# A change to a kernel

A Trainium2 kernel in Tile. Each change is traced through the code before it is run; then its result is given, and at the end why.

## The inputs

From the reference program:

~~~python
D_MODEL = 1024
BATCH = 1
SEQ = 128
DEPTH = 1
DEC_BATCH = 1
DEC_SEQ = 512
PAST_LEN = 256
GRID_W = 64
POS_BASE = 10000.0
EPS = 1e-6
HG_HEADS = 4
HG_DK = 128
HG_DV = 128
HG_WIDTH = HG_HEADS * HG_DV
HG_CHUNK = 16
SG_GROUPS = 4
SG_WIDTH = 512
SG_GROUP_DIM = SG_WIDTH // SG_GROUPS
SG_CHUNK = 128
POOL_WINDOWS = (2, 4, 8, 16)
POOL_WIDTH = 512
POOL_GROUP_DIM = POOL_WIDTH // len(POOL_WINDOWS)
N_BRANCH = 3
IN_COLS = 5 * HG_WIDTH + 2 * SG_WIDTH + POOL_WIDTH + N_BRANCH * D_MODEL
D_FF = 2816
CONV_WIDTH = 3
N_MOD = 6
kernel_name = "hybrid_hgrn2_sgmlp_pool_diffusion_step"
_drawn_inputs = setup_inputs
def setup_inputs(seed: int = 0) -> dict:
    key = jax.random.key(seed)
    ks = jax.random.split(key, 32)
    f32 = jnp.float32
    nrm = lambda k, shape, s: jax.random.normal(k, shape, f32) * s
    D = D_MODEL
    return {
        'x_prompt': nrm(ks[0], (BATCH, SEQ, D), 1.0),
        'x_sample': nrm(ks[1], (DEC_BATCH, DEC_SEQ, D), 1.0),
        'c': nrm(ks[2], (DEC_BATCH, D), 1.0),
        'state_hgrn': nrm(ks[3], (DEC_BATCH, DEPTH, 2, HG_HEADS, HG_DK, HG_DV), 0.5),
        'c_ctx': nrm(ks[4], (D,), 1.0),
        'norm_mix': 1.0 + nrm(ks[5], (DEPTH, D), 0.05),
        'norm_ffn': 1.0 + nrm(ks[6], (DEPTH, D), 0.05),
        'w_ada': nrm(ks[7], (DEPTH, D, N_MOD * D), 0.5 * D ** -0.5),
        'b_ada': nrm(ks[8], (DEPTH, N_MOD * D), 0.02),
        'w_in': nrm(ks[9], (DEPTH, D, IN_COLS), D ** -0.5),
        'lb_logits': nrm(ks[10], (DEPTH, 2, HG_WIDTH), 0.5),
        'hg_norm': 1.0 + nrm(ks[11], (DEPTH, HG_DV), 0.05),
        'w_branch_hg': nrm(ks[12], (DEPTH, HG_WIDTH, D), HG_WIDTH ** -0.5),
        'w_branch_sg': nrm(ks[13], (DEPTH, SG_WIDTH, D), SG_WIDTH ** -0.5),
        'w_branch_pool': nrm(ks[14], (DEPTH, POOL_WIDTH, D), POOL_WIDTH ** -0.5),
        'w_out': nrm(ks[15], (DEPTH, D, D), D ** -0.5),
        'sg_norm': 1.0 + nrm(ks[16], (DEPTH, SG_WIDTH), 0.05),
        'sg_w': nrm(ks[17], (DEPTH, SG_GROUPS, SG_CHUNK, SG_CHUNK), SG_CHUNK ** -0.5),
        'sg_b': 1.0 + nrm(ks[18], (DEPTH, SG_GROUPS, SG_CHUNK), 0.1),
        'pool_w': nrm(ks[19], (DEPTH, len(POOL_WINDOWS), POOL_GROUP_DIM, POOL_GROUP_DIM), POOL_GROUP_DIM ** -0.5),
        'pool_scale': 1.0 + nrm(ks[20], (DEPTH, POOL_WIDTH), 0.1),
        'ffn_up': nrm(ks[21], (DEPTH, D, 2 * D_FF), D ** -0.5),
        'ffn_conv_w': nrm(ks[22], (DEPTH, CONV_WIDTH, 2 * D_FF), CONV_WIDTH ** -0.5),
        'ffn_conv_b': nrm(ks[23], (DEPTH, 2 * D_FF), 0.02),
        'ffn_down': nrm(ks[24], (DEPTH, D_FF, D), D_FF ** -0.5),
        'final_norm': 1.0 + nrm(ks[25], (D,), 0.05),
    }
def setup_inputs(seed=0):
    import zlib
    import numpy as np
    out = dict(_drawn_inputs(seed))
    spreads = {}
    factors = {'state_hgrn': 25.202,
     'norm_ffn': 4.078,
     'hg_norm': 8.0,
     'sg_norm': 8.0,
     'sg_b': 5.271,
     'pool_scale': 4.014,
     'ffn_conv_b': 8.0}
    for name, (base, spread) in spreads.items():
        noise = np.random.default_rng([zlib.crc32(name.encode()), seed]).standard_normal(out[name].shape)
        drawn = base * np.exp(spread * noise) if base else spread * noise
        out[name] = __import__('jax').numpy.asarray(drawn.astype(out[name].dtype))
    for name, factor in factors.items():
        out[name] = (out[name] * factor).astype(out[name].dtype)
    return out
~~~

## The kernel

This version passes the check below. Parts that the changes do not touch are left out, as marked.

~~~python
from contextlib import ExitStack
import numpy as np
import concourse.bass as bass
import concourse.tile as tile
from concourse import mybir
from concourse._compat import with_exitstack
F32 = mybir.dt.float32
F32R = mybir.dt.float32r
I32 = mybir.dt.int32
AF = mybir.ActivationFunctionType
ALU = mybir.AluOpType
PSUM = bass.MemoryType.PSUM
P = 128
D = 1024
KD = D // P
TS, TP = 512, 128
T = TS + TP
NT = T // P
HALF = T // 2
GAP = 4
TF = T + GAP
H = HALF
DFF = 2816
NFF = DFF // P
HK = KD // 2
WBUFS = 9
NH = 4
# ... lines 28 to 31 left out
OFF_Q, OFF_FF, OFF_FB, OFF_ZI, OFF_ZG, OFF_ZU, OFF_ZV, OFF_ZP, OFF_GATE = (
    0, 512, 1024, 1536, 2048, 2560, 3072, 3584, 4096)
LEVELS = (1, 2, 4, 8, 16, 32, 64)
B = 32
SMALL = 5
# ... lines 37 to 50 left out
def block_kernel(ctx: ExitStack, tc, x_prompt, x_sample, state, w_ada, w_in, w_bhg, w_bsg,
# ... lines 52 to 56 left out
    def pool(stack, name, bufs=1, space=None, side="left"):
        kw = {"side": side}
        if space is not None:
            kw = {"space": space}
        return stack.enter_context(tc.tile_pool(name=name, bufs=bufs, reuse_waits="tile", **kw))
# ... lines 62 to 67 left out
    dram = ctx.enter_context(tc.tile_pool(name="dram", bufs=1, space=bass.MemoryType.DRAM))
# ... lines 69 to 99 left out
    def wraw(parts, nk, pl=None, bufs=4):
        raw = (pl or wpool).tile([P, 1024], F32, tag="raw", name="raw", bufs=bufs)
        n = sum(src.shape[-1] for _, src in parts)
        dst = raw[:, 0:nk * n].rearrange("p (a b) -> p a b", a=nk)
        for c0, src in parts:
            nc.sync.dma_start(dst[:, :, c0:c0 + src.shape[-1]], src)
        return dst
    def wpair(raw):
        nk, n = raw.shape[1:]
        return tuple(wpool.tile([P, 1024], F32R, tag="w", name=name, bufs=WBUFS)[:, 0:nk * n]
                     .rearrange("p (a b) -> p a b", a=nk) for name in ("wh", "wl"))
    def wsplit(raw):
        ws = wpair(raw)
# ... lines 113 to 116 left out
    def cols_unit(w, c0, nk=KD):
        return (w, ((c0, P),), 0, nk)
    def rows_unit(w, n, q):
        return (w, ((n * 512, 512),), 2 * q, 2)
    def unit_parts(u):
        w, spans, k0, nk = u
        at, parts = 0, []
        for c0, n in spans:
            parts.append((at, w[k0 * P:(k0 + nk) * P, c0:c0 + n].rearrange("(k p) c -> p k c", p=P)))
            at += n
        return parts
# ... lines 128 to 142 left out
    def unit(u, ahead=2):
        fetch(1)
        got, ws = fetched.pop(0)
        assert got[1:] == u[1:] and got[0] is u[0]
        fetch(ahead)
        return ws
    def mm3(out, ws, xs, first, last, more=False):
        (wh, wl), (xh, xl) = ws, xs
        nc.tensor.matmul(out, lhsT=wh, rhs=xh, start=first, stop=False, skip_group_check=more)
        nc.tensor.matmul(out, lhsT=wh, rhs=xl, start=False, stop=False, skip_group_check=more)
        nc.tensor.matmul(out, lhsT=wl, rhs=xh, start=False, stop=last, skip_group_check=more)
    now, due = [0], []
    def later(n, fn):
        at = now[0] + n
        i = sum(d <= at for d, _ in due)
        due.insert(i, (at, fn))
    def tick():
        now[0] += 1
        while due and due[0][0] <= now[0]:
            due.pop(0)[1]()
# ... lines 163 to 165 left out
    def features(ps, ws, xs, spans, nk=KD):
        for i, (a, b) in spans:
            for k in range(nk):
                mm3(ps[:, i, 0:b - a], ws(k) if callable(ws) else tuple(w[:, k, :] for w in ws),
                    tuple(x[:, k, a:b] for x in xs), k == 0, k == nk - 1)
                if k % 2 == 1:
                    tick()
    def tokens(w, n, xs, tile_, done, ahead=True):
        ws = [unit(rows_unit(w, n, q), 0) for q in range(4)]
# ... lines 175 to 210 left out
    def ada(raw, k0, ps, mixed=True):
        nk, n = raw.shape[1:]
        for k in range(nk):
            w = raw[:, k, :].rearrange("p (a g c) -> p g a c" if mixed else "p (g a c) -> p g a c", g=4, c=32)
            for g in range(4):
                tile_ = slice(32 * g, 32 * g + 32)
                nc.tensor.matmul(ps[tile_, 0:n // 4], lhsT=cs[:, k0 + k, :], rhs=w[:, g], start=(k0 + k == 0),
                                 stop=(k0 + k == KD - 1), tile_position=(0, 32 * g))
    sc1, sh1, sc2, sh2 = (keep.tile([P, KD, 2], F32, name=n) for n in ("sc1", "sh1", "sc2", "sh2"))
    b1 = keep.tile([P, 48], F32, name="b1")
    def per_feature(ps, n):
        tr = small.tile([P, 256], F32, tag="tr", name="tr", bufs=2)
        nc.vector.transpose(tr[:, 0:n * 32], ps[:, 0:n * 32])
        return tr[:, 0:n * 32].rearrange("p (a c) -> p a c", c=32)[:, :, 0:2]
    def wide(a):
        return a.rearrange("p (k v) -> p k v", v=1).to_broadcast([P, a.shape[-1], 2])
    def set_shift(sh, base, j, t):
        n = t.shape[1]
        nc.vector.tensor_tensor(sh[:, j:j + n, :], t, wide(par("b_ada", base * KD + j, n)), op=ALU.add)
    def set_scale(sc, base, gain, j, t):
        n = t.shape[1]
        jj = base * KD + j
        nc.vector.tensor_tensor(sc[:, j:j + n, :], t, wide(b1[:, jj:jj + n]), op=ALU.add)
        nc.vector.tensor_tensor(sc[:, j:j + n, :], sc[:, j:j + n, :], wide(par(gain, j, n)), op=ALU.mult)
    gscr = dram.tile([2, 2, D], F32, name="gscr")
# ... lines 236 to 241 left out
    ZS = ((0, (0, HALF)), (1, (HALF, T)))
    hx = (hpool.tile([P, KD, T], F32R, name="h1h"), hpool.tile([P, KD, T], F32R, name="h1l"))
# ... lines 244 to 246 left out
    def modulate1(k, between=lambda: None):
# ... lines 248 to 251 left out
        for v, a, b in ((0, 0, TS), (1, TS, T))[k == 0:]:
            nc.scalar.activation(full[:, a:b], xnT[:, k, a:b], AF.Identity,
                                 bias=sh1[:, k, v:v + 1], scale=sc1[:, k, v:v + 1])
        nc.scalar.activation(hx[0][:, k, :], full, AF.Copy)
        between()
        nc.vector.tensor_tensor(hx[1][:, k, :], full, hx[0][:, k, :].bitcast(F32), op=ALU.subtract)
    rs, xns, pts = {}, {}, {}
    def positions(i):
        nc.vector.tensor_tensor(xts[i][:, 0:512], xts[i][:, 0:512], pps[i][:], op=ALU.add)
        nc.vector.tensor_tensor(xts[i][:, 512:], xts[i][:, 512:], ctab[:], op=ALU.add)
    def factor(i):
# ... lines 263 to 265 left out
        rsqrt_mean(rs[i][:], ss[:], D)
    def scaled(i):
        xns[i] = spool.tile([P, D], F32, tag="xn", name="xn", bufs=3)
# ... lines 269 to 273 left out
    def transposed1(i, halves=(0, 1)):
        for hf in halves:
            copy = (nc.scalar.copy, nc.vector.tensor_copy)[hf]
            copy(xnT[:, hf * 4:hf * 4 + 4, i * P:(i + 1) * P], pts[i][hf][:])
    def conditioning():
        csig = keep.tile([P, 16], F32, name="csig")
        nc.scalar.activation(csig[:], par("c", 0, 16), AF.Sigmoid)
        nc.vector.tensor_tensor(cs[:, :, 0:2], par("c", 0, 16).rearrange("p (k v) -> p k v", v=2),
                                csig[:].rearrange("p (k v) -> p k v", v=2), op=ALU.mult)
        nc.vector.tensor_scalar(b1[:], par("b_ada", 0, 48), 1.0, None, op0=ALU.add)
    def mod1():
        for k in range(KD):
            ps = psB.tile([P, 64], F32, tag="ada", name="ps_ada", bufs=2)
            for half in range(2):
                ada(araw.pop(0), 4 * half, ps)
                if half == 1:
                    t = per_feature(ps, 2)
                    set_shift(sh1, 0, k, t[:, 0:1, :])
                    set_scale(sc1, 1, "norm_mix", k, t[:, 1:2, :])
                    if k:
                        modulate1(k)
                yield
    mods = mod1()
    with tc.manual_schedule(engines={mybir.EngineType.Activation, mybir.EngineType.DVE, mybir.EngineType.Pool}):
        nc.scalar.activation(rowsr[:], rows_[:], AF.Copy)
# ... lines 299 to 320 left out
        next(mods)
# ... lines 322 to 325 left out
        next(mods)
        transpose1(4)
        wh, wl = wpair(wzv[0])
        ws = wh, wl
        nc.scalar.activation(wh, wzv[0], AF.Copy)
# ... lines 331 to 335 left out
        next(mods)
        next(mods)
    zv_ps = {i: psA.tile([P, 512], F32, tag="zv", name=f"zv{i}", bufs=6) for i in range(5)}
    for k in range(KD):
# ... lines 340 to 349 left out
        for i in range(NT):
            tok = slice(i * P, (i + 1) * P)
            if k:
                mm3(zv_ps[i][:], tuple(x[:, k, tok] for x in hx), tuple(w[:, k % 2, :] for w in ws), False, k == KD - 1)
            elif i == 0:
                for x, w in ((0, 0), (0, 1), (1, 0)):
                    for r in range(NT):
                        nc.tensor.matmul(zv_ps[r][:], lhsT=hx[x][:, k, r * P:(r + 1) * P], rhs=ws[w][:, k % 2, :],
                                         start=(x + w == 0), stop=False)
            if i == 1:
                next(mods, None)
                next(mods, None)
    lb = keep.tile([P, 8], F32, name="lb")
    lb1 = keep.tile([P, 8], F32, name="lb1")
    tc.keep_in_program_order(nc.vector.tensor_tensor(lbe[:], par("lb", 0, 8), par("lb", 0, 8), op=ALU.subtract))
    nc.gpsimd.memset(lbr[:], float(np.e))
# ... lines 366 to 368 left out
    nc.vector.tensor_tensor(lb[:], lbe[:], lbe[:], op=ALU.subtract)
    nc.vector.tensor_scalar(lb1[:], lb[:], -1.0, 1.0, op0=ALU.mult, op1=ALU.add)
# ... lines 371 to 379 left out
    zk = pool(zst, "zk", side="right")
    def store_v(i, ps):
        vt = zk.tile([P, T], F32, tag="u", name="v", bufs=7)[:, 0:512]
        nc.scalar.activation(vt, ps, AF.Copy)
        nc.sync.dma_start(vscr[:, i, :], vt)
    zi_ps = [psA.tile([P, 512], F32, tag="zv", name="zi", bufs=6) for i in range(NT)]
    for q in range(4):
        ws = unit(rows_unit(w_in, OFF_ZI // 512, q), min(2, 3 - q))
        for k in (2 * q, 2 * q + 1):
            for i in range(NT):
                mm3(zi_ps[i][:], tuple(x[:, k, i * P:(i + 1) * P] for x in hx), tuple(w[:, k % 2, :] for w in ws),
# ... lines 391 to 395 left out
    ps_px = pool(zps, "ps_px", bufs=1, space=PSUM)
    ps_q = pool(zps, "ps_q", bufs=5, space=PSUM)
    def px_tile(name="px"):
        return ps_px.tile([P, 2, 512], F32, tag="px", name=name)
    def q_tile():
        return ps_q.tile([P, 512], F32, tag="q", name="q")[:, 0:HALF]
    def halves(ap):
        return ap.rearrange("p (h c) -> p h c", h=2)
    x11, x12, x21, x22 = (xnT[:, a:a + HK, c:c + HALF] for a in (0, HK) for c in (0, HALF))
    zq1, zq2, zt3 = (tuple(zk.tile([P, HK, HALF], F32R, name=name + part) for part in "hl")
                     for name in ("zq1", "zq2", "zt3"))
    zq4 = tuple(x[:, 0:HK, HALF:] for x in hx)
# ... lines 408 to 417 left out
    z11, z21, z22 = (tuple(x[:, a:a + HK, c:c + HALF] for x in hx) for a, c in ((0, 0), (HK, 0), (HK, HALF)))
    merged = mpool.tile([P, KD, T], F32, tag="m", name="merged")
    sgw = zk.tile([P, NH, P], F32, tag="sgw", name="sgw", bufs=1)
    nc.sync.dma_start(sgw[:], sg_wT)
    sgb = zk.tile([P, NH, P], F32, tag="sgb", name="sgb", bufs=1)
    nc.sync.dma_start(sgb[:], sg_b)
    edge = zk.tile([P, 4, 2, 8], F32, name="edge")
    nc.sync.dma_start(edge[:], edge_c)
    def branch_operand(pl, name):
        return (pl.tile([P, NH, T], F32R, tag="oh", name=name + "h", bufs=1),
                pl.tile([P, NH, T], F32R, tag="ol", name=name + "l", bufs=1))
    osg = branch_operand(zk, "osg")
    zpairs = iter([OFF_ZU, OFF_ZU + 2 * P] + [OFF_GATE + D + j * P for j in range(0, KD, 2)]
                  + [OFF_ZP + 2 * P, OFF_GATE + 2 * D, OFF_ZP]
                  + [OFF_GATE + 2 * D + j * P for j in range(2, KD, 2)])
    def pair_forms():
        c0 = next(zpairs, None)
        if c0 is None:
            yield None
        raws = [wraw(unit_parts(cols_unit(w_in, c)), KD) for c in (c0, c0 + P)]
        a11, a12, a21, a22 = (half_of(r, n) for r in raws for n in range(2))
        sm = zk.tile([P, HK * P], F32, tag="s", name="s", bufs=1)[:].rearrange("p (k c) -> p k c", k=HK)
        nc.vector.tensor_tensor(sm, a21, a22, op=ALU.add)
        nc.vector.tensor_tensor(a21, a21, a11, op=ALU.add)
        f = {}
        def put(ws, *names):
            for n, name in enumerate(names):
                f[name] = tuple(half_of(w, n) for w in ws)
        put(wsplit(raws[0]), "A11", "A12")
        nc.vector.tensor_tensor(a11, a11, sm, op=ALU.add)
        nc.vector.tensor_tensor(a12, a12, a11, op=ALU.add)
        ws = wpool.tile([P, 1024], F32R, tag="w", name="ws", bufs=WBUFS)[:].rearrange("p (k c) -> p k c", k=KD)
# ... lines 450 to 452 left out
        yield f
        put(wsplit(raws[1]), "w", "A22")
        yield f
    pending = []
    def z_pair(done, extra=()):
        f = made.pop()
        extra = list(extra) + [lambda: None] * 2
        def product(bank, what, xs, first=False):
            for k in range(HK):
                mm3(bank, tuple(w[:, k, :] for w in f[what]), tuple(x[:, k, :] for x in xs),
                    first and k == 0, k == HK - 1, not first)
                if k % 2 == 1:
                    tick()
        a, b = q_tile(), q_tile()
        product(a, "A11", z11, True)
        product(b, "A12", z21, True)
        while pending:
            pending.pop(0)()
        g0, g1 = (zk.tile([P, T], F32, tag="u", name="z", bufs=7) for _ in range(2))
        ev = [zk.tile([P, HALF], F32, tag="ev", name="ev", bufs=3)[:] for _ in range(3)]
        nc.scalar.activation(ev[0], a, AF.Copy)
        c = q_tile()
        product(c, "s", zq1, True)
        forms = pair_forms()
        nc.scalar.activation(ev[1], c, AF.Copy)
        nc.vector.tensor_tensor(g0[:, 0:HALF], b, ev[0], op=ALU.add)
        product(a, "t", zq2)
        nc.scalar.activation(ev[2], a, AF.Copy)
        following = next(forms)
        extra[0]()
        product(c, "u", z22)
        if following:
            next(forms)
            made.append(following)
        nc.vector.tensor_tensor(g0[:, HALF:], c, ev[2], op=ALU.add)
        product(a, "w", zt3)
        nc.vector.tensor_tensor(g1[:, HALF:], a, ev[1], op=ALU.add)
        done(0, g0)
        extra[1]()
        def rest():
            product(a, "A22", zq4)
            done(1, g1, a)
        pending.append(rest)
    def activated(func):
        def done(n, g, a=None):
            if n == 0:
                nc.scalar.activation(g[:], g[:], func)
            else:
                nc.scalar.activation(g[:, HALF:], g[:, HALF:], func, scale=-1.0)
                nc.scalar.activation(g[:, 0:HALF], a, func, scale=-1.0)
        return done
    def spatial(g, u):
        px = px_tile()[:].rearrange("p a (b c) -> p (a b) c", c=P)
        for i in range(NT):
            nc.tensor.matmul(px[:, i, :], lhsT=vsg[:, i, g * P:(g + 1) * P], rhs=sgw[:, g, :], start=True, stop=True)
        mix = zk.tile([P, T], F32, tag="u", name="mix", bufs=7)[:].rearrange("p (a b) -> p a b", a=NT)
        bias = sgb[:, g:g + 1, :].to_broadcast([P, NT, P])
        nc.vector.scalar_tensor_tensor(mix, px[:, 0:NT, :], par("sg_norm", g), bias, op0=ALU.mult, op1=ALU.add)
        mixf = mix.rearrange("p a b -> p (a b)")
        nc.vector.tensor_tensor(mixf, mixf, u[:], op=ALU.mult)
        split(osg[0][:, g, :], osg[1][:, g, :], mixf)
# ... lines 514 to 558 stand in the diff
            nc.tensor.matmul(px[:, h, to:to + n], lhsT=pw[:, g, :], rhs=pooled[:, z0:z0 + n], start=True, stop=True)
        nc.scalar.activation(halves(opl[0][:, g, :]), px[:, :, 0:HALF], AF.Copy, scale=par("pool_scale", g))
        nc.vector.scalar_tensor_tensor(halves(opl[1][:, g, :]), px[:, :, 0:HALF], par("pool_scale", g),
                                       halves(opl[0][:, g, :].bitcast(F32)), op0=ALU.mult, op1=ALU.subtract)
    scratch_ = []
    def pooling(g, z):
        w = WINDOWS[g]
        if not scratch_:
            a = wide_scratch("pooling")
            scratch_.extend(a[:, n * ZW:(n + 1) * ZW] for n in range(4))
        zp, *ws = scratch_[g % 2], scratch_[2], scratch_[3]
        for a, b in ((0, ZA), (ZA + TS, ZB), (ZB + TP, ZW)):
            nc.vector.memset(zp[:, a:b], 0.0)
        for sign, src, a, b in z:
            nc.scalar.activation(zp[:, a + ZA:b + ZA] if b <= TS else zp[:, a + ZB - TS:b + ZB - TS], src, AF.Copy,
                                 scale=sign)
        s = zp
        lo, hi = 0, ZW
        m = 1
        while m < w:
# ... lines 579 to 581 left out
            nc.vector.tensor_tensor(s2[:, lo:hi], s[:, lo - a:hi - a], s[:, lo + b:hi + b], op=ALU.add)
            s = s2
            m *= 2
        e = w // 2
        for r, c0 in ((0, ZA), (1, ZA + TS - e)):
            step = ZB - ZA if r == 0 else ZB + TP - ZA - TS
            a = s
            view = bass.AP(a.tensor, a.offset + c0, [list(a.ap[0]), [step, 2], [1, e]])
            nc.vector.tensor_tensor(view, view, edge[:, g:g + 1, r, 0:e].to_broadcast([P, 2, e]), op=ALU.mult)
        for z0, n in ((ZA, TS), (ZB, TP)):
            nc.vector.scalar_tensor_tensor(zp[:, z0:z0 + n], s[:, z0:z0 + n], 1.0 / w, zp[:, z0:z0 + n],
                                           op0=ALU.mult, op1=ALU.subtract)
        later(8, lambda: pool_out(g, zp))
    ready = []
    def branch_weights(w_b, j):
        raw = wraw(unit_parts(cols_unit(w_b, j * P, NH)), NH)
        both = zk.tile([P, 2 * NH, P], F32R, tag="wb", name="wb", bufs=2)
        split(both[:, 0:NH, :], both[:, NH:, :], raw)
# ... lines 600 to 606 stand in the diff
            g, m = halves(gates[n][:]), merged[:, j + n, :]
            if j + n in apart:
                for i, (a, b) in ZS:
                    ps = q_tile()
                    for k in range(NH):
                        mm3(ps, tuple(w[:, k, :] for w in ws), tuple(x[:, k, a:b] for x in o), k == 0, k == NH - 1)
                    nc.vector.tensor_tensor(halves(m)[:, i, :] if first else g[:, i, :], ps, g[:, i, :], op=ALU.mult)
            else:
                ps = px_tile()
                features(ps, ws, o, ZS, NH)
                nc.vector.tensor_tensor(halves(m) if first else g, ps[:, :, 0:HALF], g, op=ALU.mult)
            if not first:
                nc.vector.tensor_tensor(m, m, gates[n][:], op=ALU.add)
        if j == 0:
            branch_weights(w_b, 0)
        return [lambda n=n: columns(n) for n in range(2)]
    sigmoid = activated(AF.Sigmoid)
    def gate_pair(extra):
        gates = []
        def done(n, g, a=None):
            gates.append(g)
# ... lines 628 to 634 stand in the diff
    def pool_pair(g0, extra):
        def pool_done(n, g, a=None):
            parts = [(-1.0, a, 0, HALF)] if n else [(1.0, g[:, 0:HALF], 0, HALF)]
            parts += [((1.0, -1.0)[n], g[:, x:y], x, y) for x, y in ((HALF, TS), (TS, T))]
            pooling(g0 + n, parts)
        z_pair(pool_done, extra)
    pool_pair(2, extra)
# ... lines 642 to 650 stand in the diff
        extra = extra[2:]
    extra += products(KD - 2, w_bpool, opl, gates[KD - 2], False, (KD - 2,))
    while pending:
        pending.pop(0)()
    for n in range(2):
        nc.sync.dma_start(zq4[n].bitcast(F32), qscr[:, n])
    for f in extra:
        f()
    drain()
    zps.close()
    zst.close()
    ogst = ExitStack()
    og = pool(ogst, "og")
    oh = (og.tile([P, NH, T], F32R, name="ohgh"), og.tile([P, NH, T], F32R, name="ohgl"))
    hzst = ExitStack()
    hz = pool(hzst, "hz", side="right")
    hz.tile([P, 16], F32, name="space")
    hst = ExitStack()
    hp = pool(hst, "hp", side="right")
    masks = hp.tile([P, SMALL, B], I32, name="masks")
    nc.sync.dma_start(masks[:], masks_c)
    same = hp.tile([P, B], F32, name="same")
# ... lines 673 to 689 stand in the diff
        q = hz.tile([P, T], F32, tag="q", name="q", bufs=1)
        tot = hz.tile([P, 2, T], F32, tag="tot", name="tot", bufs=2)
        xk = hz.tile([P, 2, T], F32, tag="xk", name="xk", bufs=2)
# ... lines 693 to 715 stand in the diff
        sf = [hp.tile([P, P], F32, tag=f"sf{c}", name=f"sf{c}") for c in range(4)]
        sb = [hp.tile([P, P], F32, tag=f"sb{c}", name=f"sb{c}") for c in range(4)]
        nc.sync.dma_start(sf[0][:], state[0, 0, 0, h])
        nc.sync.dma_start(sb[3][:], state[0, 0, 1, h])
        xq = hp.tile([P, 2, T], F32, tag="xq", name="xq")
        nc.vector.tensor_tensor(xq[:], tot[:], q[:].rearrange("p (a t) -> p a t", a=1).to_broadcast([P, 2, T]),
                                op=ALU.mult)
        kd = hp.tile([P, T], F32, tag="kd", name="kd", bufs=2)
        nc.vector.tensor_tensor(kd[:], xk[:, 0, :], xk[:, 1, :], op=ALU.add)
        def scores(px, ck, rhs, to):
            for i in range(NT):
                for g in range(P // B):
# ... lines 728 to 739 stand in the diff
            ck = hp.tile([P, T], F32, tag="kd", name="ck", bufs=2)
            nc.scalar.activation(ck[:].rearrange("p (b s m) -> p b s m", s=2, m=m), level_view(xk, 0, T, m), AF.Copy)
            kv = level_view(xk, 0, T, m)
# ... lines 743 to 749 stand in the diff
                scores(px, ck, lambda i, g: level_view(xq, i * P + g // 2 * 2 * B, 2 * B, m),
                       lambda g: slice(g // 2 * 2 * B, (g // 2 + 1) * 2 * B))
            else:
                scores(px, ck, lambda i, g: xq[:, 1 - g // 2, i * P + (1 - g // 2) * 2 * B:i * P + (2 - g // 2) * 2 * B],
                       lambda g: slice((1 - g // 2) * 2 * B, (2 - g // 2) * 2 * B))
                nc.scalar.activation(at[:], px[:, 0:NT, :], AF.Copy)
                for g in range(P // B):
                    rows = slice(g * B, (g + 1) * B)
                    nc.scalar.activation(at[rows, :, rows], near[rows, :, :], AF.Copy)
# ... lines 759 to 765 stand in the diff
            ev, od = (bass.AP(a.tensor, a.offset + o, [list(a.ap[0]), [2, 2 * x]]) for o in (0, 1))
            nc.vector.tensor_tensor(t2[:, 0:2 * x], ev, od, op=ALU.mult)
            tot = t2
# ... lines 769 to 783 stand in the diff
                for c in range(3):
                    nc.vector.scalar_tensor_tensor(sf[c + 1][:], sf[c][:], tot[:, NT + c:NT + c + 1], pu[:, c, :],
                                                   op0=ALU.mult, op1=ALU.add)
            else:
                for c in (3, 2, 1):
                    nc.vector.scalar_tensor_tensor(sb[c - 1][:], sb[c][:], tot[:, c:c + 1], pu[:, c - 1, :],
                                                   op0=ALU.mult, op1=ALU.add)
            ns = hp.tile([P, P], F32, tag="ns", name="ns", bufs=2)
            nc.scalar.activation(ns[:], pu[:, 3, :], AF.Copy)
            nc.sync.dma_start(new_state[0, 0, d, h], ns[:])
        yield 3
        po = aux_tile("o")
        for i in range(NT):
            tok = slice(i * P, (i + 1) * P)
            nc.tensor.matmul(po[:, i, :], lhsT=at[:, i, :], rhs=v[:, i, hv], start=True, stop=(i == 4))
            if i < 4:
                nc.tensor.matmul(po[:, i, :], lhsT=xq[:, 1, tok], rhs=sf[i][:], start=False, stop=False)
                nc.tensor.matmul(po[:, i, :], lhsT=xq[:, 0, tok], rhs=sb[i][:], start=False, stop=True)
        o = hp.tile([P, NT, P], F32, tag="kd", name="o", padded_shape=[P, NT, P], bufs=2)
# ... lines 803 to 807 left out
        nc.vector.tensor_tensor(o[:], po[:, 0:NT, :],
                                rs[:].rearrange("p (i a) -> p i a", a=1).to_broadcast([P, NT, P]), op=ALU.mult)
        yield 6
        pt = aux_tile("ot")
        for i in range(NT):
            nc.tensor.transpose(pt[:, i, :], o[:, i, :], ident[:])
        og_ = hp.tile([P, T], F32, tag="kd", name="og_", bufs=2)
        nc.vector.scalar_tensor_tensor(og_[:].rearrange("p (i t) -> p i t", i=NT), pt[:, 0:NT, :],
                                       par("hg_norm"), gz[:].rearrange("p (i t) -> p i t", i=NT),
                                       op0=ALU.mult, op1=ALU.mult)
        split(oh[0][:, h, :], oh[1][:, h, :], og_[:])
    ready = []
    LEVEL_TICKS = (3, 3, 3, 3, 2, 2, 2)
    def all_heads():
        for h in range(NH):
            while len(ready) <= h:
                yield 1
            yield from head(h, *ready[h])
    steps = all_heads()
    def step():
        n = next(steps, None)
        if n is not None:
            later(n, step)
    step()
    for h in range(NH):
        ready.append(head_inputs(h))
    gates = []
    for tag in ("tot", "xk"):
        g = hz.tile([P, 2, T], F32, tag=tag, name="hgate2", bufs=2)
        gates += [g[:, 0, :], g[:, 1, :]]
    gates += [hz.tile([P, T], F32, tag=tag, name="hgate", bufs=b)[:]
              for tag, b in (("gz", 2), ("sig", 2), ("sig", 2), ("q", 1))]
    mst = ExitStack()
    for n, (what, j) in enumerate(HG_ORDER):
        if n == 6:
            drain()
# ... lines 844 to 856 stand in the diff
    ogst.close()
    h1st.close()
    bst = ExitStack()
    bp = pool(bst, "bp")
    hfp = pool(bst, "hfp")
    b12st = ExitStack()
    b12p = pool(b12st, "b12p")
    gst = ExitStack()
    gp = pool(gst, "gp", side="right")
    gate = load_gate(gp, 0)
    x2 = mpool.tile([P, NT, D], F32, tag="m", name="x2")
    nc.sync.dma_start(x2[:, 0:4, :], xscr[:].rearrange("(i p) d -> p i d", p=P))
    nc.sync.dma_start(x2[:, 4, :], x_prompt[0])
    x2scr = dram.tile([P, NT, D], F32, name="x2scr")
    def quarter(pl, name):
        return tuple(pl.tile([P, HK, H], F32R, tag="bf", name=name + part, bufs=6) for part in "hl")
    b11, b21, b22 = (quarter(bp, name) for name in ("b11", "b21", "b22"))
    b12 = tuple(b12p.tile([P, HK, H], F32R, name="b12" + part) for part in "hl")
# ... lines 875 to 877 left out
    def residual(i, n, ps, t):
        sl = slice(n * 512, (n + 1) * 512)
        nc.vector.tensor_tensor(t, ps, gate[:, i // 4, sl], op=ALU.mult)
        nc.vector.tensor_tensor(x2[:, i, sl], x2[:, i, sl], t, op=ALU.add)
    first_half = keep.tile([P, 2, NT], F32, name="first_half")
    def squares(i, n, sq, r):
# ... lines 884 to 886 left out
        if n == 0:
            nc.gpsimd.tensor_scalar(fh, ss[:], 1.0 / D, EPS, op0=ALU.mult, op1=ALU.add)
            return None
        rs = small.tile([P, 1], F32, name="rs")
        rsqrt_mean(rs[:], ss[:], D, fh)
        return rs
    def project(i, n, ps):
        residual(i, n, ps, hz.tile([P, T], F32, tag="gz", name="rt", bufs=2)[:, 0:512])
        xn = hz.tile([P, 2, T], F32, tag="tot", name="xn2", bufs=2)[:].rearrange("p a b -> p (a b)")[:, 0:D]
# ... lines 896 to 901 left out
        next(steps, None)
        rs = squares(i, n, xn[:, 0:512], 0)
        next(steps, None)
# ... lines 905 to 907 left out
        next(steps, None)
# ... lines 909 to 917 left out
    def transposed(i):
        pt = [up_tile().rearrange("p (k t) -> p k t", k=HK) for hf in range(2)]
        for k in range(KD):
            nc.tensor.transpose(pt[k // HK][:, k % HK, :], xns[i][:, k * P:(k + 1) * P], ident[:])
# ... lines 922 to 924 left out
        for c, op in ((sc2, ALU.mult), (sh2, ALU.add)):
            nc.vector.tensor_tensor(x[:, 0:HK, :], pt[0] if op == ALU.mult else x[:, 0:HK, :],
                                    c[:, 0:HK, vv:vv + 1].to_broadcast([P, HK, P]), op=op)
        for k in range(HK, KD):
            nc.scalar.activation(x[:, k, :], pt[1][:, k - HK, :], AF.Identity, bias=sh2[:, k, vv:vv + 1],
                                 scale=sc2[:, k, vv:vv + 1])
            if k == 5:
                yield
        parts = []
        if t0 < H:
            c = slice(t0, min(t1, H))
            parts += [(b, c, h2[:, k:k + HK, c]) for k, b in ((0, b11), (HK, b21))]
        if t1 > H:
            c = slice(max(t0, H), t1)
            parts += [(b, slice(c.start - H, c.stop - H), h2[:, k:k + HK, c]) for k, b in ((0, b12), (HK, b22))]
        for (hi, lo), c, src in parts:
            nc.scalar.activation(hi[:, :, c], src, AF.Copy)
        yield
        for (hi, lo), c, src in parts:
            nc.vector.tensor_tensor(lo[:, :, c], src, hi[:, :, c].bitcast(F32), op=ALU.subtract)
        yield
    pst = ExitStack()
    ps_f = pool(pst, "ps_f", bufs=8, space=PSUM)
# ... lines 948 to 950 left out
    def up_raw(p, s):
        return wraw(unit_parts(cols_unit(ffn_up, (p + s * NFF) * P)), KD)
    def sums(p):
        s = hz.tile([P, T], F32, tag="q", name="s", bufs=1)[:, 0:512].rearrange("p (k c) -> p k c", k=HK)
        a21, a22 = (half_of(raws[p, 1], n) for n in range(2))
        nc.vector.tensor_tensor(s, a21, a22, op=ALU.add)
        nc.vector.tensor_tensor(a21, a21, half_of(raws[p, 0], 0), op=ALU.add)
        forms[p, "sum"] = s
    def sums2(p):
        a11, a12 = (half_of(raws[p, 0], n) for n in range(2))
        nc.vector.tensor_tensor(a11, a11, forms[p, "sum"], op=ALU.add)
        nc.vector.tensor_tensor(a12, a12, a11, op=ALU.add)
    def high(p, what, src, room=None):
        room = room or wpair(src)
        if len(src.shape) == 3 and src.shape[1] == HK:
            hi, lo = room[0][:, 0:HK, :], room[0][:, HK:KD, :]
        else:
            hi, lo = room
        nc.scalar.activation(hi, src, AF.Copy)
# ... lines 970 to 978 left out
    def first_unit(p):
        raws[p, 0] = up_raw(p, 0)
        if p == 0:
            room = tuple(hz.tile([P, 2, T], F32, tag="xk", name="w2", bufs=2)[:].rearrange("p a b -> p (a b)")
                         [:, 0:D].bitcast(F32R).rearrange("p (k c) -> p k c", k=KD) for _ in range(2))
            high(p, "A1", raws[p, 0], room)
            low(p, "A1")
        else:
            hi = one_form()[0]
            nc.scalar.activation(hi, raws[p, 0], AF.Copy)
            los = [hz.tile([P, T], F32, tag="sig", name="w2", bufs=2)[:, 0:512].bitcast(F32R)
                   .rearrange("p (k c) -> p k c", k=HK) for _ in range(2)]
# ... lines 991 to 993 left out
    def product(p, what, bank, xs, first=False):
        if what[0:2] == "A1":
            hi, lo = forms[p, "A1"][0:2]
            n = int(what[2])
            ws = (half_of(hi, n), lo[n] if isinstance(lo, list) else half_of(lo, n))
        elif what == "s":
# ... lines 1000 to 1002 left out
        for k in range(HK):
            mm3(bank[:, 0:H], tuple(w[:, k, :] for w in ws), tuple(x[:, k, :] for x in xs),
                first and k == 0, k == HK - 1, not first)
# ... lines 1006 to 1012 left out
    def evacuate(p, n, bank):
        nc.scalar.activation(evs[p][:, n, :], bank[:, 0:H], AF.Copy)
    def pieces(u, half):
        if half == 0:
            return [(u[:, 0:H], slice(0, H))]
        return [(u[:, H:TS], slice(0, TS - H)), (u[:, TS + GAP:TF], slice(TS - H, H))]
    def add_to(u, half, bank, ev):
        for to, c in pieces(u, half):
            nc.vector.tensor_tensor(to, bank[:, c], ev[:, c], op=ALU.add)
    def conv_weight(p, s, r):
        return nconv[:, 3 * p + r:3 * p + r + 1] if s and p >= PLAIN else par("conv_w", 3 * (p + s * NFF) + r)
    def conv_first(p, s, tag):
# ... lines 1025 to 1027 left out
        nc.scalar.activation(accs[p, s][:], us[p][:, s, :], AF.Identity, bias=par("conv_b", jj), scale=w)
    def conv_rest(p, s):
        w0, w2 = (conv_weight(p, s, r) for r in (0, 2))
        acc, u = accs[p, s], us[p][:, s, :]
        for w, o, x in ((w0, acc[:, 1:TF], u[:, 0:TF - 1]), (w2, acc[:, 0:TF - 1], u[:, 1:TF])):
            nc.vector.scalar_tensor_tensor(o, x, w, o, op0=ALU.mult, op1=ALU.add)
# ... lines 1034 to 1037 left out
    f11, f12, f21, f22 = (h2[:, a:a + HK, c:c + H] for a in (0, HK) for c in (0, H))
    def input_sums(n, a, b):
# ... lines 1040 to 1042 left out
        elif n == 1:
            nc.vector.tensor_tensor(x12, x22, x12, op=ALU.subtract)
        elif n == 2:
# ... lines 1046 to 1056 left out
    q1, q2, t3, q4 = (tuple(tp.tile([P, HK, H], F32R, name=name + part) for part in "hl")
# ... lines 1058 to 1060 left out
    def parts_of(p, what, n):
        hi, lo = forms[p, what][0:2]
        return half_of(hi, n), lo[n] if isinstance(lo, list) else half_of(lo, n)
    def plain(p, s, half):
        bank = up_tile()
        for n, xs in enumerate(((b11, b21), (b12, b22))[half]):
            ws = parts_of(p, ("A1", "A2")[s], n)
            for k in range(HK):
                mm3(bank[:, 0:H], tuple(w[:, k, :] for w in ws), tuple(x[:, k, :] for x in xs),
                    n + k == 0, n + k == HK)
        def copy():
            for to, c in pieces(us[p][:, s, :], half):
                nc.scalar.activation(to, bank[:, c], AF.Copy)
# ... lines 1074 to 1076 left out
    for p in range(PLAIN):
        us[p] = hz.tile([P, 2, TF], F32, tag="tot", name="u", bufs=2)
# ... lines 1079 to 1085 left out
    next(steps)
    high(1, "A2", raws[1, 1])
    next(steps)
# ... lines 1089 to 1091 left out
    next(steps)
# ... lines 1093 to 1096 left out
    copies.append(plain(1, 1, 0))
# ... lines 1098 to 1137 left out
    def down(i, n, k, ws, piece=None):
        t0 = i * P
        for c, ps in pss[i] if piece is None else [pss[i][piece]]:
# ... lines 1141 to 1155 left out
            evs[p] = hz.tile([P, 4, H], F32, tag="xk", name="ev", bufs=2)
# ... lines 1157 to 1169 left out
            us[p] = hz.tile([P, 2, TF], F32, tag="tot", name="u", bufs=2)
            if seeded:
                evs[p] = hz.tile([P, 4, H], F32, tag="xk", name="ev", bufs=2)
# ... lines 1173 to 1247 left out
        nc.scalar.activation(h0, h0, AF.Copy, scale=rs[:])
# ... lines 1249 to 1253 left out
    for at, (n, k) in enumerate(order):
# ... lines 1255 to 1297 left out
def constants():
# ... lines 1299 to 1311 left out
    near = np.arange(B)
    masks = np.zeros((P, SMALL, B), np.int32)
# ... lines 1314 to 1324 left out
def layout(i):
# ... lines 1326 to 1340 left out
    gate_b = i["b_ada"][0].reshape(6, 4, 1, 256)[[2, 5]]
# ... lines 1342 to 1362 left out
~~~

## The check

Each version is built for the chip and then run in the instruction-level simulator with its race detector on. The run must end, and the outputs must be finite and agree with the reference within bounds. A version can fail by a data race, a semaphore race, a deadlock, NaN or inf, wrong values, a read of memory that it has not written, or a refusal by the build. The simulator fills memory that was never written with NaN and refuses most reads of bytes that still belong to an earlier tile. Tile gives a tile its slot at its first write; tiles of one tag take their slots in the order in which the code first writes them, while other ready work may be reordered; a deadlock over slots is found when the kernel is built. The race detector takes semaphore waits and drains, with what follows from them, as order. Queue order serves between TensorE's matmuls and transposes, except in the row-tile case below; on another engine it does not order a compute instruction's write after an earlier compute instruction's read, whatever the distance. It also counts as data races, when nothing orders them, two engines on one PSUM bank and 32-partition quadrant, reads included; two matmuls from different row tiles of one tiling mode into one bank and quadrant; and two Pool instructions in which different Q7 cores both read or both write the same 16 partitions, the cores being counted from each operand's start partition. A wait on an engine's compute instruction covers its earlier compute instructions. Most reads of SBUF or PSUM bytes last written under another tensor's name are refused, padding included.

## Change 1, to the kernel above

~~~diff
--- before.py
+++ after.py
@@ -514,45 +514,12 @@
     forms = pair_forms()
     made = [next(forms)]
     next(forms)
-    ada_plan = [(m, k) for m in (2, 5, 3, 4) for k in range(KD)]
-    ada_raws = []
-    def fetch_ada(n):
-        while ada_plan and len(ada_raws) < n:
-            m, k = ada_plan.pop(0)
-            ada_raws.append(wraw(unit_parts((w_ada, ((m * D, D),), k, 1)), 1, zk, 2))
-    gb = []
-    def ada_gate(n, ps):
-        g = zk.tile([P, HK * P], F32, tag="s", name="g", bufs=1)[:, 0:256]
-        if n == 0:
-            gb.append(zk.tile([P, NH, P], F32, tag="sgb", name="gb", bufs=1)[:].rearrange("p (n a) b -> p n (a b)", n=2))
-            nc.sync.dma_start(gb[0], gate_b)
-        nc.vector.tensor_tensor(g, ps, gb[0][:, n, :], op=ALU.add)
-        for q in range(4):
-            nc.sync.dma_start(gscr[n, :, q * 256:(q + 1) * 256], g[32 * q:32 * q + 2, :])
-    def ada_rest():
-        for m in (2, 5, 3, 4):
-            ps = ps_px.tile([P, 256], F32, tag="ada", name="ada")[:]
-            for k in range(KD):
-                fetch_ada(1)
-                ada(ada_raws.pop(0), k, ps, m in (3, 4))
-                fetch_ada(2)
-                if k == KD - 1:
-                    if m in (2, 5):
-                        ada_gate(m // 3, ps)
-                    elif m == 3:
-                        set_shift(sh2, 3, 0, per_feature(ps, KD))
-                    else:
-                        set_scale(sc2, 4, "norm_ffn", 0, per_feature(ps, KD))
-                if k % 2 == 1:
-                    yield
-    rest = ada_rest()
-    idle = [lambda: next(rest)]
     gelu = activated(AF.Gelu_apprx_tanh)
     for g0 in (0, 2):
         def gelu_done(n, u, a=None, g0=g0):
             gelu(n, u, a)
             later(6, lambda: spatial(g0 + n, u))
-        z_pair(gelu_done, idle if g0 else ())
+        z_pair(gelu_done)
     def pool_out(g, pooled):
         px = px_tile()
         for h, to, z0, n in ((0, 0, ZA, HALF), (1, 0, ZA + HALF, TS - HALF), (1, TS - HALF, ZB, TP)):
@@ -600,7 +567,6 @@
         ready.append((both[:, 0:NH, :], both[:, NH:, :]))
     def products(j, w_b, o, gates, first, apart=()):
         def columns(n):
-            next(rest, None)
             if j + n + 1 < KD:
                 branch_weights(w_b, j + n + 1)
             ws = ready.pop(0)
@@ -628,7 +594,7 @@
             sigmoid(n, g, a)
         z_pair(done, extra)
         return gates
-    extra = idle
+    extra = []
     for j in range(0, KD, 2):
         gates = gate_pair(extra)
         extra = products(j, w_bsg, osg, gates, True)
@@ -642,9 +608,9 @@
     opl = branch_operand(zk, "opl")
     pw = zk.tile([P, NH, P], F32, tag="sgw", name="pw", bufs=1)
     nc.sync.dma_start(pw[:], pool_w)
-    gates = {0: gate_pair(idle)}
-    pool_pair(0, idle)
-    extra = list(idle)
+    gates = {0: gate_pair([])}
+    pool_pair(0, [])
+    extra = []
     for j in range(2, KD, 2):
         extra += products(j - 2, w_bpool, opl, gates[j - 2], False, (KD - 2,))
         gates[j] = gate_pair(extra[:2])
@@ -673,17 +639,55 @@
     nc.sync.dma_start(same[:], same_c)
     v = hp.tile([P, NT, 512], F32, name="v")
     pst = ExitStack()
-    ps_aux = pool(pst, "ps_aux", bufs=2, space=PSUM)
-    ps_mm = pool(pst, "ps_mm", bufs=2, space=PSUM)
-    def mm_tile(name="mm"):
-        return ps_mm.tile([P, 2, 512], F32, tag="mm", name=name)
+    ps_aux = pool(pst, "ps_aux", bufs=1, space=PSUM)
+    ps_near = pool(pst, "ps_near", bufs=2, space=PSUM)
+    ps_ada = pool(pst, "ps_ada", bufs=1, space=PSUM)
+    ps_mm = pool(pst, "ps_mm", bufs=3, space=PSUM)
+    def near_tile(name, n=4, c=P):
+        return ps_near.tile([P, 512], F32, tag="near", name=name)[:, 0:n * c].rearrange("p (n c) -> p n c", n=n)
     def aux_tile(name="aux"):
         return ps_aux.tile([P, 8, P], F32, tag="aux", name=name)
-    def z_cols(c0):
-        ws = unit(cols_unit(w_in, c0))
-        ps = mm_tile()
-        features(ps, ws, hx, ZS)
-        return ps
+    def by_halves(u, xs, done):
+        ws = unit(u)
+        for a, b in (z for _, z in ZS):
+            ps = ps_mm.tile([P, 512], F32, tag="mm", name="mm")[:, 0:HALF]
+            for k in range(u[3]):
+                mm3(ps, tuple(w[:, k, :] for w in ws), tuple(x[:, k, a:b] for x in xs), k == 0, k == u[3] - 1)
+                if k % 2 == 1:
+                    tick()
+            done(slice(a, b), ps)
+    def z_cols(c0, done):
+        by_halves(cols_unit(w_in, c0), hx, done)
+    ada_plan = [(m, k) for m in (2, 5, 3, 4) for k in range(KD)]
+    ada_raws = []
+    gb = hp.tile([P, 2, 256], F32, name="gb")
+    nc.sync.dma_start(gb[:], gate_b)
+    def fetch_ada(n):
+        while ada_plan and len(ada_raws) < n:
+            m, k = ada_plan.pop(0)
+            ada_raws.append(wraw(unit_parts((w_ada, ((m * D, D),), k, 1)), 1, hp, 2))
+    def ada_gate(n, ps):
+        g = hp.tile([P, 256], F32, tag="ag", name="g", bufs=1)
+        nc.vector.tensor_tensor(g[:], ps, gb[:, n, :], op=ALU.add)
+        for q in range(4):
+            nc.sync.dma_start(gscr[n, :, q * 256:(q + 1) * 256], g[32 * q:32 * q + 2, :])
+    def ada_rest():
+        for m in (2, 5, 3, 4):
+            ps = ps_ada.tile([P, 512], F32, tag="ada", name="ada")[:, 0:256]
+            for k in range(KD):
+                fetch_ada(1)
+                ada(ada_raws.pop(0), k, ps, m in (3, 4))
+                fetch_ada(2)
+                if k == KD - 1:
+                    if m in (2, 5):
+                        ada_gate(m // 3, ps)
+                    elif m == 3:
+                        set_shift(sh2, 3, 0, per_feature(ps, KD))
+                    else:
+                        set_scale(sc2, 4, "norm_ffn", 0, per_feature(ps, KD))
+                yield
+    rest = ada_rest()
+    fetch_ada(2)
     def flat(t):
         return t[:].rearrange("p a b -> p (a b)")
     def head_inputs(h):
@@ -693,23 +697,29 @@
         gz = hz.tile([P, T], F32, tag="gz", name="gz", bufs=2)
         def sig():
             return hz.tile([P, T], F32, tag="sig", name="sig", bufs=2)
-        def forget(ps, d):
+        def forget(c0, d):
             at = slice(d * NH + h, d * NH + h + 1)
-            for to, sign, bias in ((tot[:, 1 - d, :], 1.0, lb[:, at]), (xk[:, d, :], -1.0, 0.0)):
-                sg = sig()
-                nc.scalar.activation(halves(sg[:]), ps[:, :, 0:HALF], AF.Sigmoid, scale=sign)
-                nc.scalar.activation(to, sg[:], AF.Identity, scale=lb1[:, at], bias=bias)
-        def silu(ps, dst, scale):
+            sgs = [sig() for _ in range(2)]
+            to = (tot[:, 1 - d, :], 1.0, lb[:, at]), (xk[:, d, :], -1.0, 0.0)
+            def done(t, ps):
+                for sg, (x, sign, bias) in zip(sgs, to):
+                    nc.scalar.activation(sg[:, t], ps, AF.Sigmoid, scale=sign)
+                if t.stop == T:
+                    for sg, (x, sign, bias) in zip(sgs, to):
+                        nc.scalar.activation(x, sg[:], AF.Identity, scale=lb1[:, at], bias=bias)
+            z_cols(c0, done)
+        def silu(c0, dst, scale):
             sg = sig()
-            nc.scalar.activation(halves(sg[:]), ps[:, :, 0:HALF], AF.Sigmoid)
-            nc.vector.scalar_tensor_tensor(halves(dst[:]), ps[:, :, 0:HALF], scale, halves(sg[:]),
-                                           op0=ALU.mult, op1=ALU.mult)
-        silu(z_cols(OFF_Q + h * P), q, float(P) ** -0.5)
+            def done(t, ps):
+                nc.scalar.activation(sg[:, t], ps, AF.Sigmoid)
+                nc.vector.scalar_tensor_tensor(dst[:, t], ps, scale, sg[:, t], op0=ALU.mult, op1=ALU.mult)
+            z_cols(c0, done)
+        silu(OFF_Q + h * P, q, float(P) ** -0.5)
         if h == 0:
             nc.sync.dma_start(v[:], vscr[:])
-        forget(z_cols(OFF_FF + h * P), 0)
-        forget(z_cols(OFF_FB + h * P), 1)
-        silu(z_cols(OFF_ZG + h * P), gz, 1.0)
+        forget(OFF_FF + h * P, 0)
+        forget(OFF_FB + h * P, 1)
+        silu(OFF_ZG + h * P, gz, 1.0)
         return q, tot, xk, gz
     def head(h, q, tot, xk, gz):
         hv = slice(h * P, (h + 1) * P)
@@ -728,12 +738,13 @@
                     rows = slice(g * B, (g + 1) * B)
                     nc.tensor.matmul(px[rows, i, to(g)], lhsT=ck[:, i * P + g * B:i * P + (g + 1) * B], rhs=rhs(i, g),
                                      start=True, stop=True, tile_position=(0, g * B))
+            next(rest)
         near = hp.tile([P, NT, B], F32, tag="near", name="near")
         at = hp.tile([P, NT, P], F32, tag="at", name="at")
         yield 3
-        px = aux_tile("scores")
+        px = near_tile("scores", NT, B)
         scores(px, kd, lambda i, g: q[:, i * P + g * B:i * P + (g + 1) * B], lambda g: slice(0, B))
-        nc.vector.tensor_tensor(near[:], px[:, 0:NT, 0:B],
+        nc.vector.tensor_tensor(near[:], px,
                                 same[:].rearrange("p (a t) -> p a t", a=1).to_broadcast([P, NT, B]), op=ALU.mult)
         x = T
         for n, m in enumerate(LEVELS):
@@ -743,7 +754,7 @@
             nc.vector.tensor_tensor(kv, kv, sibling_view(tot, x + 1, -(x + 1), x, T, m), op=ALU.mult)
             yield LEVEL_TICKS[n]
             if n < SMALL:
-                px = aux_tile("scores")
+                px = near_tile("scores", NT, B)
                 scores(px, ck, lambda i, g: level_view(xq, i * P + g * B, B, m), lambda g: slice(0, B))
             elif m == B:
                 px = aux_tile("scores")
@@ -759,7 +770,7 @@
             qv = level_view(xq, 0, T, m)
             nc.vector.tensor_tensor(qv, qv, sibling_view(tot, 1, x - 1, x, T, m), op=ALU.mult)
             if n < SMALL:
-                nc.vector.copy_predicated(near[:], masks[:, n:n + 1, :].to_broadcast([P, NT, B]), px[:, 0:NT, 0:B])
+                nc.vector.copy_predicated(near[:], masks[:, n:n + 1, :].to_broadcast([P, NT, B]), px)
             x //= 2
             t2 = hp.tile([P, T >> (n % 2)], F32, tag=f"tot{n % 2}", name="tot2")
             a = tot[:]
@@ -769,15 +780,15 @@
         yield 2
         kts = []
         for d, chunks in enumerate(((0, 1, 2, 4), (1, 2, 3, 4))):
-            px = aux_tile("kt")
+            px = near_tile("kt")
             for n, c in enumerate(chunks):
                 nc.tensor.transpose(px[:, n, :], xk[:, d, c * P:(c + 1) * P], ident[:])
             k = hp.tile([P, 4, P], F32, tag="kt", name="kt", bufs=2)
-            nc.scalar.activation(k[:], px[:, 0:4, :], AF.Copy)
+            nc.scalar.activation(k[:], px, AF.Copy)
             kts.append((chunks, k))
         yield 2
         for d, (chunks, k) in enumerate(kts):
-            pu = aux_tile("upd")
+            pu = near_tile("upd")
             for n, c in enumerate(chunks):
                 nc.tensor.matmul(pu[:, n, :], lhsT=k[:, n, :], rhs=v[:, c, hv], start=True, stop=True)
             if d == 0:
@@ -844,13 +855,12 @@
             hst.close()
             mg = pool(mst, "mg", side="right")
             mx = (mg.tile([P, KD, T], F32R, name="mh"), mg.tile([P, KD, T], F32R, name="ml"))
+        g = gates[j]
         if what == "g":
-            ps = z_cols(OFF_GATE + j * P)
-            nc.scalar.activation(halves(gates[j]), ps[:, :, 0:HALF], AF.Sigmoid)
+            z_cols(OFF_GATE + j * P, lambda t, ps: nc.scalar.activation(g[:, t], ps, AF.Sigmoid))
         else:
-            ps, g = mm_tile(), gates[j]
-            features(ps, unit(cols_unit(w_bhg, j * P, NH)), oh, ZS, NH)
-            nc.vector.tensor_tensor(halves(g), ps[:, :, 0:HALF], halves(g), op=ALU.mult)
+            by_halves(cols_unit(w_bhg, j * P, NH), oh,
+                      lambda t, ps: nc.vector.tensor_tensor(g[:, t], ps, g[:, t], op=ALU.mult))
             nc.vector.tensor_tensor(merged[:, j, :], merged[:, j, :], g, op=ALU.add)
             split(mx[0][:, j, :], mx[1][:, j, :], merged[:, j, :])
     pst.close()
~~~

### Trace

1. Hunks in order.
   - Hunk 1: the z phase loses its adaLN plan (`ada_plan`, `gb`, `ada_rest`, tag `ada` in `ps_px`, tag `raw` in `zk`).
   - Hunks 2-4: `next(rest, None)` and `idle` go; the extras become empty lists.
   - Hunk 5: the head-phase PSUM pools become aux 1, near 2, ada 1, mm 3. `by_halves` is new, and the ada plan moves into `hp`.
   - Hunk 6: `forget` and `silu` take a column and work per half.
   - Hunks 7-10: `scores` calls `next(rest)`. The small levels, `kt` and `upd` use `near_tile`.
   - Hunk 11: gate and branch products go by halves.

2. PSUM space. An aux tile is 8*128*4 = 4096 B, 2 banks, times 1. Near is 1 bank times 2, ada is 1, mm is 1 bank times 3. The sum is 2+2+1+3 = 8 banks, exactly the 8 that exist. Before it was 2*2 + 2*2 = 8. It fits.

3. Does `next(rest)` ever run past the generator? A StopIteration inside the generator `head` would be an error. `ada_rest` now yields after every k: 4*8 = 32 yields. `next(rest)` stands after the `for i` loop of `scores`, so it runs once per call. Each head calls `scores` once for kd and once for each of the seven `LEVELS`, through `n < SMALL`, `m == B` or `else`: 8 calls. Four heads give 32. Call 1 does m=2, k=0; call 8 does k=7 and `ada_gate(0)`; call 16 ends m=5; call 24 sets `sh2`; call 32 runs `set_scale(sc2, ...)` before its yield. The counts match exactly, and nothing is left undone.

4. Are the results there before they are read? `gscr` is read by `load_gate(gp, 0)`, and `sc2`/`sh2` by `transposed`, both after `ogst.close()`. The heads must finish before `hst.close()` at n == 6, where `drain()` stands. Its body is left out, but the heads' own output already depended on it. `fetch_ada` first reads `w_ada` at k=0 with two raws; the pop then refetches, giving at most two live tiles against bufs=2. The refetch follows the matmuls that read the first slot, so no slot cycle arises.

5. ada operands. `ps` is [P,512] sliced to 0:256, and group g writes partitions 32g..32g+31, 256 columns, from K=128 at `tile_position=(0, 32 * g)`. There is one row tile and four different quadrants. The accumulation runs over 8 calls with other matmuls between them. Could another start=True clear its bits? The Trainium skill's PSUM page says that `first_mm` clears only the 2 KiB bank it writes. The ada tile has a whole bank, so no other group touches it. `cs` is allocated in left-out lines; its former reads ran through the z phase, and whether its pool outlives `zst` is not printed.

6. `near_tile`. For scores, n=5 and c=32 give 160 columns; px[rows, i, 0:32] fills all 128 partitions. `near[:]`, the mask broadcast and px are all [P,5,32]. For `kt` and `upd`, 4*128 = 512 columns fill one bank. Each scores matmul is a complete group, so the clearing of bits by the next one loses nothing. Every px is read by one DVE operation or one ACT copy before the third tile of the tag is needed. `pu` for d=0 needs the `kt` tile copied to `k`, which is issued earlier.

7. aux with one buffer. The order is scores (m=32), then the same px again in the `else` branch, copy to `at`, then `po`, then `pt`. The variable px is not reassigned between n=5 and n=6. `pt` transposes o, whose inputs are the reads of `po`; those reads end before `pt` needs the slot. There is no cycle.

8. `forget`. Two sig tiles of bufs=2 are held together: half 0 writes sg0[0:320] and sg1[0:320], half 1 writes 320:640, and at t.stop == 640 both Identity activations read full rows. An earlier sg from `silu` is released by a DVE operation that needs neither of the new ones. sig therefore drains. The coverage is complete, with no unwritten column.

9. Timing of first writes against `q` (bufs=1). `by_halves` calls `done` after 4 ticks instead of 8. Head 0 starts at tick 33 and issues its q scores at 36; q of head 1 is written at 36, after that tick. By the printed yields a head lasts 3+18+2+2+3+6 = 34 ticks, so head 1 starts at 67 and reads q at 70, while q of head 2 is written at 68. For head 2 the figures are 101/104 against 100. So the new q's write is issued before the old q's last reads. Is that a cycle? The old reads are the `xq` multiply (DVE) and the kd scores (PE). They need kd, xq and a near slot, all fed by earlier head work, never the new q, a sig slot or an mm slot.

10. What the blocked write holds: one mm bank and one sig tile. Two mm banks remain; after they fill, the next z matmuls wait for a slot. The old head's kd scores are written before the z matmuls that would wait for that slot, and ready DVE work may be scheduled past the waiting write. The slot is then released. The gate tile on `tot` moves from about tick 136 to 132 and the one on `xk` from about 152 to 148, against head 2's end near 135, with the same outcome: head 2's remaining step uses neither its `tot` nor its `xk` tile. This closes through reordering, so it is the most delicate place for a build deadlock.

11. SBUF. `hp` gains raw 8192, gb 2048 and ag 1024 = 11264 B. Printed head-phase tiles: hx 40960, oh 20480, merged 20480, wpool 53248, hz 33344, hp about 37504+11264; near 217,280 B. The z phase of the passing code held hx, merged and wpool (114688), zk 95744 and vsg (5*512*4 = 10240): near 220,700, if vsg has room of its own. The head phase is then smaller than one that already built. The shared `keep` total is left out, so an exact sum cannot be formed; the comparison is favourable but not proof.

12. The z phase without ada. `z_pair(gelu_done)` takes `extra=()`; two empty lambdas pad it. `gate_pair([])` is padded likewise, and `extra[:2]` works on empty lists. The removed closures held no waits that z data relied on, since Tile derives them from tile accesses. `gb` now has its own tile and DMA in `hp` before `ada_gate` reads it.

13. Gates. `g = gates[j]` is an AP of [P,640]; `g[:, t]` is written for both halves before the `merged` add. `unit(u)` is called in the same order of units, so its assertions hold. Ticks per unit are unchanged: 4 per half for nk=8, 2 per half for nk=4.

14. Weighing: no certain fault is found. The riskiest new access is the early write of `q`, closed by the independence of head h's readers from the mm and sig slots. SBUF room comes next, then the unseen pool of `cs`. The forecast is that the version passes.

Verdict before the run: it passes the check (chance of passing: 77 in 100).

### Result

The version read memory that it had not written, or went out of bounds.

~~~text
RuntimeError: Attempt to read data for sbuf tensor oplh_2221 (id: 259) accessed memory that's potentially conflicting with
  - osgh_1029 (line 427, id: 121)
~~~

## Trying a fix

A read of `oplh` meets bytes last written as `osgh` (both tag "oh", bufs=1): a column group was read before `pool_out` wrote it. `pool_pair(0, [])` leaves group 1 in `pending`. The next `z_pair`, from `gate_pair(extra[:2])`, runs it after products a and b; its `done` calls `pooling(1, ...)`, which defers `pool_out(1, ...)` by 8 ticks. Products "s" and "t" give 4 ticks, then `extra[0]()` runs. Formerly that was `idle`, and "u" and "w" brought the other 4 before `extra[1]()` read `opl`. With `extra = []` the first column stands in `extra[0]` and reads group 1 at tick 4. The repair must keep that place empty; an empty lambda restores every column's place. The other `idle` uses stood alone, and `z_pair` pads those, with `spatial(3)` still in time.

~~~diff
--- before.py
+++ after.py
@@ -611,5 +611,5 @@
     gates = {0: gate_pair([])}
     pool_pair(0, [])
-    extra = []
+    extra = [lambda: None]
     for j in range(2, KD, 2):
         extra += products(j - 2, w_bpool, opl, gates[j - 2], False, (KD - 2,))
~~~

The first pool column returns to `extra[1]`, after products "s", "t", "u" and "w": 8 ticks, on the last of which `pool_out(1, ...)` is issued, so all four groups of `opl` are written. The patch adds no tile and no instruction, and later columns regain their passing order. The build already accepted slots and space. What remains is the head phase, which the first fault may hide: the pool of `cs`, or a race around the new PSUM tiles. Chance of passing: 85 in 100.

The patched version passed the check.

The run confirms that the one-line patch removes the refused read and that nothing else fails the check; the patched version was not run on a chip. It cures the fault and keeps every part of the change, giving up only the earlier place of the pool columns. "The repair must keep that place empty" is too strong: by the code, a delay of 4 ticks for group 1 alone, `later(4 if g == 1 else 8, lambda: pool_out(g, zp))`, would also put the write first, though no run tried it. A delay of 4 for every group would not do: the four ticks of the last `w_bsg` column, which is `extra[1]` of `pool_pair(2, extra)`, would call `pool_out(2, ...)` before `opl` and `pw` are assigned.

## Why change 1 failed

The deciding rule, that most reads of bytes last written under another tensor's name are refused, comes from the message and the check. Before the change, the one `idle` entry in `extra` kept the first pool column behind the deferred `pool_out`. By the code, a chip would also be harmed: the matmul precedes its producer in program order, so it would take stale `osg` values (not run).

The trace in hindsight. Step 12 went wrong. It says that "`extra[:2]` works on empty lists", but at j=2 the list already holds the two `columns` closures from `products`, so nothing there is empty. It also asks only whether the removed closures "held no waits" and never examines their position. Tile orders a read after a write only if the write comes first in the code, and here the write is deferred by `later(8, ...)`.

Counting ticks from `done(1, g1, a)` to each entry of `extra` would have shown it. Step 14's "no certain fault is found" falls with it, since this order is fixed by the Python code on every schedule. Step 14 ranked the early write of `q` as riskiest, after steps 9 and 10 had looked there for a slot deadlock; the patched version keeps those lines and passes.

To carry over. When a placeholder is removed from a list of callbacks that is consumed by position, rerun the first trips and count the ticks between each deferred writer and the callback that reads its result.
